# Norm hook positions in the late-ordered GEMMs, and a flattened loop in the final FFN tail

A Trainium2 kernel in Tile, reviewed for correctness before it was run.

## The reference

~~~python
import math
import jax, jax.numpy as jnp
from jax import lax
import numpy as np
D_MODEL = 1024
BATCH = 1
SEQ = 512
DEPTH = 2
HEAD_DIM = 64
ROPE_THETA = 10000.0
NORM_EPS = 1e-6
Q_BLOCK = 128
BIG = 1e9
NSA_HEADS = 8
NSA_KV_GROUPS = 2
NSA_HEADS_PER_GROUP = NSA_HEADS // NSA_KV_GROUPS
CMP_BLOCK = 32
CMP_STRIDE = 16
CMP_HIDDEN = 256
SLC_BLOCK = 64
SLC_TOPK = 16
WINDOW = 512
NSA_WIDTH = NSA_HEADS * HEAD_DIM
NSA_KV_WIDTH = NSA_KV_GROUPS * HEAD_DIM
DIFF_HEADS = 4
DIFF_QK_WIDTH = DIFF_HEADS * 2 * HEAD_DIM
DIFF_V_DIM = 2 * HEAD_DIM
DIFF_WIDTH = DIFF_HEADS * DIFF_V_DIM
SGU_CHUNK = 128
SGU_GROUPS = 4
SGU_WIDTH = 512
SGU_GROUP_DIM = SGU_WIDTH // SGU_GROUPS
N_BRANCHES = 3
BRANCH_WIDTH = 512
D_FF = -(-8 * D_MODEL // (3 * 256)) * 256
IN_SPLITS = [NSA_WIDTH, 6 * NSA_KV_WIDTH, NSA_HEADS * 3,
             DIFF_QK_WIDTH, DIFF_QK_WIDTH, DIFF_WIDTH, 2 * SGU_WIDTH]
D_IN = sum(IN_SPLITS)
IN_OFFSETS = [int(v) for v in np.cumsum(IN_SPLITS)[:-1]]
kernel_name = "hybrid_nsa_diffattn_sgu_block"
def rmsnorm(x, g):
    xf = x.astype(jnp.float32)
    y = xf * lax.rsqrt(jnp.mean(xf * xf, axis=-1, keepdims=True) + NORM_EPS)
    return y.astype(x.dtype) * g
def rope(x, positions):
    half = x.shape[-1] // 2
    inv_freq = ROPE_THETA ** (-jnp.arange(half, dtype=jnp.float32) / half)
    ang = positions.astype(jnp.float32)[..., None] * inv_freq
    cos = jnp.cos(ang)[:, :, None, :].astype(x.dtype)
    sin = jnp.sin(ang)[:, :, None, :].astype(x.dtype)
    x1, x2 = x[..., :half], x[..., half:]
    return jnp.concatenate([x1 * cos - x2 * sin, x2 * cos + x1 * sin], axis=-1)
def masked_softmax(logits, mask):
    lf = jnp.where(mask, logits.astype(jnp.float32), -1e30)
    p = jax.nn.softmax(lf, axis=-1)
    return jnp.where(mask, p, 0.0)
def map_query_blocks(fn, seq):
    out = lax.map(fn, jnp.arange(seq // Q_BLOCK))
    nb, b, t, w = out.shape
    return out.transpose(1, 0, 2, 3).reshape(b, nb * t, w)
def nsa_attention(q, k_cmp, v_cmp, k_slc, v_slc, k_win, v_win, gates, positions,
                  pos_k, wk1, wk2, pos_v, wv1, wv2):
    B, S = q.shape[:2]
    G, HPG, d = NSA_KV_GROUPS, NSA_HEADS_PER_GROUP, HEAD_DIM
    scale = d ** -0.5
    q_rot = rope(q, positions)
    k_slc = rope(k_slc, positions)
    k_win = rope(k_win, positions)
    n_cmp = (S - CMP_BLOCK) // CMP_STRIDE + 1
    cmp_idx = np.arange(n_cmp)[:, None] * CMP_STRIDE + np.arange(CMP_BLOCK)[None, :]
    cmp_end = jnp.asarray(np.arange(n_cmp) * CMP_STRIDE + CMP_BLOCK - 1)
    def compress(kv, pos_emb, w1, w2):
        blocks = kv[:, cmp_idx] + pos_emb[:, None, :]
        blocks = blocks.transpose(0, 1, 3, 2, 4).reshape(B, n_cmp, G, CMP_BLOCK * d)
        return jax.nn.gelu(blocks @ w1) @ w2
    kc = compress(k_cmp, pos_k, wk1, wk2)
    vc = compress(v_cmp, pos_v, wv1, wv2)
    n_slc = S // SLC_BLOCK
    slc_k = min(SLC_TOPK, n_slc)
    c_start = np.arange(n_cmp)[:, None] * CMP_STRIDE
    s_start = np.arange(n_slc)[None, :] * SLC_BLOCK
    overlap = jnp.asarray(((c_start < s_start + SLC_BLOCK) &
                           (c_start + CMP_BLOCK > s_start)).astype(np.float32))
    slc_starts = jnp.arange(n_slc) * SLC_BLOCK
    blk_ids = jnp.arange(n_slc)
    kb = k_slc.reshape(B, n_slc, SLC_BLOCK, G, d).transpose(0, 3, 1, 2, 4)
    vb = v_slc.reshape(B, n_slc, SLC_BLOCK, G, d).transpose(0, 3, 1, 2, 4)
    gather = jax.vmap(jax.vmap(lambda blocks, ids: blocks[ids]))
    k_win_pad = jnp.pad(k_win, ((0, 0), (WINDOW, 0), (0, 0), (0, 0)))
    v_win_pad = jnp.pad(v_win, ((0, 0), (WINDOW, 0), (0, 0), (0, 0)))
    def block(i):
        s0 = i * Q_BLOCK
        t = s0 + jnp.arange(Q_BLOCK)
        qg = lax.dynamic_slice_in_dim(q, s0, Q_BLOCK, axis=1).reshape(B, Q_BLOCK, G, HPG, d)
        qrg = lax.dynamic_slice_in_dim(q_rot, s0, Q_BLOCK, axis=1).reshape(B, Q_BLOCK, G, HPG, d)
        gb = lax.dynamic_slice_in_dim(gates, s0, Q_BLOCK, axis=1).reshape(B, Q_BLOCK, G, HPG, 3)
        logit_c = jnp.einsum('btghd,bngd->bghtn', qg, kc) * scale
        p_c = masked_softmax(logit_c, cmp_end[None, :] <= t[:, None])
        o_cmp = jnp.einsum('bghtn,bngd->btghd', p_c.astype(vc.dtype), vc)
        imp = jnp.einsum('bghtn,nj->bgtj', p_c, overlap)
        eligible = slc_starts[None, :] <= t[:, None]
        cur = t // SLC_BLOCK
        forced = (blk_ids[None, :] == 0) | (blk_ids[None, :] == cur[:, None]) | \
                 (blk_ids[None, :] == cur[:, None] - 1)
        score = jnp.where(forced, BIG, jnp.where(eligible, imp, -BIG))
        _, idx = lax.top_k(score, slc_k)
        ks = gather(kb, idx).reshape(B, G, Q_BLOCK, slc_k * SLC_BLOCK, d)
        vs = gather(vb, idx).reshape(B, G, Q_BLOCK, slc_k * SLC_BLOCK, d)
        kpos = (idx[..., None] * SLC_BLOCK + jnp.arange(SLC_BLOCK)).reshape(B, G, Q_BLOCK, slc_k * SLC_BLOCK)
        mask_s = (kpos <= t[None, None, :, None])[:, :, None]
        logit_s = jnp.einsum('btghd,bgtkd->bghtk', qrg, ks) * scale
        p_s = masked_softmax(logit_s, mask_s)
        o_slc = jnp.einsum('bghtk,bgtkd->btghd', p_s.astype(vs.dtype), vs)
        kw = lax.dynamic_slice_in_dim(k_win_pad, s0, Q_BLOCK + WINDOW, axis=1)
        vw = lax.dynamic_slice_in_dim(v_win_pad, s0, Q_BLOCK + WINDOW, axis=1)
        wpos = s0 - WINDOW + jnp.arange(Q_BLOCK + WINDOW)
        mask_w = (wpos[None, :] <= t[:, None]) & (wpos[None, :] > t[:, None] - WINDOW) & (wpos[None, :] >= 0)
        logit_w = jnp.einsum('btghd,bkgd->bghtk', qrg, kw) * scale
        p_w = masked_softmax(logit_w, mask_w)
        o_win = jnp.einsum('bghtk,bkgd->btghd', p_w.astype(vw.dtype), vw)
        out = gb[..., 0:1] * o_cmp + gb[..., 1:2] * o_slc + gb[..., 2:3] * o_win
        return out.reshape(B, Q_BLOCK, NSA_WIDTH)
    return map_query_blocks(block, S)
def diff_attention(q, k, v, positions, lq1, lk1, lq2, lk2, subln_g, lambda_init):
    B, S = q.shape[:2]
    scale = HEAD_DIM ** -0.5
    q = rope(q, positions)
    k = rope(k, positions)
    lam = (jnp.exp(jnp.sum(lq1 * lk1).astype(jnp.float32))
           - jnp.exp(jnp.sum(lq2 * lk2).astype(jnp.float32)) + lambda_init)
    kpos = jnp.arange(S)
    def block(i):
        s0 = i * Q_BLOCK
        t = s0 + jnp.arange(Q_BLOCK)
        qb = lax.dynamic_slice_in_dim(q, s0, Q_BLOCK, axis=1)
        logits = jnp.einsum('bthd,bshd->bhts', qb, k) * scale
        p = masked_softmax(logits, kpos[None, :] <= t[:, None])
        p = p.reshape(B, DIFF_HEADS, 2, Q_BLOCK, S)
        a = p[:, :, 0] - lam * p[:, :, 1]
        o = jnp.einsum('bhts,bshe->bthe', a.astype(v.dtype), v)
        o = rmsnorm(o, subln_g) * (1.0 - lambda_init)
        return o.reshape(B, Q_BLOCK, DIFF_WIDTH)
    return map_query_blocks(block, S)
def chunked_sgu(uv, norm_g, w_s, b_s):
    B, S = uv.shape[:2]
    z = jax.nn.gelu(uv)
    u, v = z[..., :SGU_WIDTH], z[..., SGU_WIDTH:]
    v = rmsnorm(v, norm_g).reshape(B, S // SGU_CHUNK, SGU_CHUNK, SGU_GROUPS, SGU_GROUP_DIM)
    causal = jnp.tril(jnp.ones((SGU_CHUNK, SGU_CHUNK), dtype=bool))
    w = jnp.where(causal[None], w_s, 0.0)
    s = jnp.einsum('gts,bnsgc->bntgc', w, v) + b_s.T[:, :, None]
    return u * s.reshape(B, S, SGU_WIDTH)
def setup_inputs(seed: int = 0) -> dict:
    key = jax.random.key(seed)
    ks = iter(jax.random.split(key, 40))
    L, D, d = DEPTH, D_MODEL, HEAD_DIM
    def normal(shape, scale):
        return jax.random.normal(next(ks), shape, jnp.float32) * scale
    def gain(shape):
        return 1.0 + normal(shape, 0.05)
    x = normal((BATCH, SEQ, D), 1.0)
    offset = jax.random.randint(next(ks), (BATCH, 1), 0, 4096, dtype=jnp.int32)
    positions = offset + jnp.arange(SEQ, dtype=jnp.int32)[None, :]
    return {
        "x": x,
        "positions": positions,
        "attn_norm": gain((L, D)),
        "w_in": normal((L, D, D_IN), D ** -0.5),
        "cmp_pos_k": normal((L, CMP_BLOCK, d), 0.1),
        "cmp_k_w1": normal((L, CMP_BLOCK * d, CMP_HIDDEN), (CMP_BLOCK * d) ** -0.5),
        "cmp_k_w2": normal((L, CMP_HIDDEN, d), CMP_HIDDEN ** -0.5),
        "cmp_pos_v": normal((L, CMP_BLOCK, d), 0.1),
        "cmp_v_w1": normal((L, CMP_BLOCK * d, CMP_HIDDEN), (CMP_BLOCK * d) ** -0.5),
        "cmp_v_w2": normal((L, CMP_HIDDEN, d), CMP_HIDDEN ** -0.5),
        "diff_lq1": normal((L, d), 0.1),
        "diff_lk1": normal((L, d), 0.1),
        "diff_lq2": normal((L, d), 0.1),
        "diff_lk2": normal((L, d), 0.1),
        "diff_subln": gain((L, DIFF_V_DIM)),
        "sgu_norm": gain((L, SGU_WIDTH)),
        "sgu_w": normal((L, SGU_GROUPS, SGU_CHUNK, SGU_CHUNK), 0.5 * SGU_CHUNK ** -0.5),
        "sgu_b": 1.0 + normal((L, SGU_GROUPS, SGU_CHUNK), 0.1),
        "w_branch_a": normal((L, NSA_WIDTH, D), NSA_WIDTH ** -0.5),
        "w_branch_b": normal((L, DIFF_WIDTH, D), DIFF_WIDTH ** -0.5),
        "w_branch_c": normal((L, SGU_WIDTH, D), SGU_WIDTH ** -0.5),
        "w_merge": normal((L, D, N_BRANCHES * D), D ** -0.5),
        "b_merge": normal((L, N_BRANCHES * D), 0.02),
        "w_out": normal((L, D, D), D ** -0.5),
        "ffn_norm": gain((L, D)),
        "w_ffn1": normal((L, D, D_FF), D ** -0.5),
        "w_ffn3": normal((L, D, D_FF), D ** -0.5),
        "w_ffn2": normal((L, D_FF, D), D_FF ** -0.5),
        "final_norm": gain((D,)),
    }
def reference(x, positions, attn_norm, w_in, cmp_pos_k, cmp_k_w1, cmp_k_w2, cmp_pos_v, cmp_v_w1,
              cmp_v_w2, diff_lq1, diff_lk1, diff_lq2, diff_lk2, diff_subln, sgu_norm, sgu_w, sgu_b,
              w_branch_a, w_branch_b, w_branch_c, w_merge, b_merge, w_out, ffn_norm, w_ffn1,
              w_ffn3, w_ffn2, final_norm):
    B, S, D = x.shape
    for l in range(DEPTH):
        lambda_init = 0.8 - 0.6 * math.exp(-0.3 * l)
        h = rmsnorm(x, attn_norm[l])
        proj = h @ w_in[l]
        q_a, kv_a, g_a, q_b, k_b, v_b, uv_c = jnp.split(proj, IN_OFFSETS, axis=-1)
        k_cmp, v_cmp, k_slc, v_slc, k_win, v_win = [
            t.reshape(B, S, NSA_KV_GROUPS, HEAD_DIM) for t in jnp.split(kv_a, 6, axis=-1)]
        o_a = nsa_attention(q_a.reshape(B, S, NSA_HEADS, HEAD_DIM), k_cmp, v_cmp, k_slc, v_slc,
                            k_win, v_win, jax.nn.sigmoid(g_a).reshape(B, S, NSA_HEADS, 3), positions,
                            cmp_pos_k[l], cmp_k_w1[l], cmp_k_w2[l], cmp_pos_v[l], cmp_v_w1[l], cmp_v_w2[l])
        o_b = diff_attention(q_b.reshape(B, S, 2 * DIFF_HEADS, HEAD_DIM),
                             k_b.reshape(B, S, 2 * DIFF_HEADS, HEAD_DIM),
                             v_b.reshape(B, S, DIFF_HEADS, DIFF_V_DIM), positions,
                             diff_lq1[l], diff_lk1[l], diff_lq2[l], diff_lk2[l], diff_subln[l], lambda_init)
        o_c = chunked_sgu(uv_c, sgu_norm[l], sgu_w[l], sgu_b[l])
        gates = jax.nn.sigmoid(h @ w_merge[l] + b_merge[l]).reshape(B, S, N_BRANCHES, D)
        mixed = (gates[:, :, 0] * (o_a @ w_branch_a[l])
                 + gates[:, :, 1] * (o_b @ w_branch_b[l])
                 + gates[:, :, 2] * (o_c @ w_branch_c[l]))
        x = x + mixed @ w_out[l]
        h = rmsnorm(x, ffn_norm[l])
        x = x + (jax.nn.silu(h @ w_ffn1[l]) * (h @ w_ffn3[l])) @ w_ffn2[l]
    return rmsnorm(x, final_norm)
_drawn_inputs = setup_inputs
def setup_inputs(seed=0):
    import zlib
    import numpy as np
    out = dict(_drawn_inputs(seed))
    spreads = {}
    factors = {'cmp_pos_k': 27.906,
     'diff_lk1': 3.413,
     'sgu_norm': 7.115,
     'b_merge': 8.0,
     'cmp_pos_v': 3.014}
    for name, (base, spread) in spreads.items():
        noise = np.random.default_rng([zlib.crc32(name.encode()), seed]).standard_normal(out[name].shape)
        drawn = base * np.exp(spread * noise) if base else spread * noise
        out[name] = __import__('jax').numpy.asarray(drawn.astype(out[name].dtype))
    for name, factor in factors.items():
        out[name] = (out[name] * factor).astype(out[name].dtype)
    return out
~~~

## The kernel before

This version gave wrong values:

~~~text
output 0 (1, 512, 1024): relative error 5.498e-02 (under 2e-2 is asked for); farthest at (0, 329, 429): 0.22286532819271088 for -0.14879973232746124
~~~

Parts that the change does not touch are left out, as marked.

~~~python
import math
from contextlib import ExitStack
import numpy as np
import concourse.bass as bass
import concourse.bacc as bacc
import concourse.tile as tile
from concourse import mybir
from concourse.bass_utils import run_bass_kernel_spmd
F32 = mybir.dt.float32
F32R = mybir.dt.float32r
I32 = mybir.dt.int32
AF = mybir.ActivationFunctionType
OP = mybir.AluOpType
PSUM = bass.MemoryType.PSUM
DRAM = bass.MemoryType.DRAM
L, D, S, HD, DFF = 2, 1024, 512, 64, 2816
P, TT, KT, FT = 128, 4, 8, 22
EPS = 1e-6
NEG = -1e30
MAGIC = 12582912.0
QA, KC, VC, KS, VS, KW, VW, GA, QB, KB, VB, UU, VV = (
    0, 512, 640, 768, 896, 1024, 1152, 1280, 1304, 1816, 2328, 2840, 3352)
D_FIN = (10, 17, 31, 34)
D_CMP = (0, 5, 8, 12, 15, 26)
D_ROPE = (2, 11, 16, 19)
D_MX, D_ACT, D_OA, D_XP = (25, 27), (7, 19), (1, 4, 17), 2
D_NORM = (11, 15)
W_NSA, W_DIFF, LAG = 500, 1300, 3
POOLED = {"w": 512, "u": 512, "g": 512}
(P_AN, P_FN, P_BM, P_SG, P_SUB, P_PK, P_PV, P_FIN) = (0, 8, 16, 40, 44, 45, 61, 77)
NPAR = 85
(C_ID, C_MASK, C_BLK, C_CM, C_VAL, C_TRI, C_FREQ) = (0, 128, 640, 768, 896, 900, 1028)
NCON = 1029
def pair_cols(bases):
    a = np.concatenate([np.arange(b, b + 32) for b in bases])
    return a, a + 32
def chunk_table():
    names = []
    for n in ("KR", "QA0", "QA1", "QB0", "QB1", "KB0", "KB1"):
        names += [(n, "A"), (n, "B")]
    names += [("kc",), ("vc",)] + [("u", m) for m in range(4)]
    t = {n: 1024 for n in names}
    for b in "abc":
        for m in range(8):
            t[("g" + b, m)] = 1024
            t[("b" + b, m)] = 512
    for m in range(8):
        t[("out", m)] = 1024
    for m in range(FT):
        t[("f1", m)] = 1024
        t[("f3", m)] = 1024
    for c in range(22):
        t[("f2", c)] = 1024
    t[("v", 0)] = t[("v", 1)] = 840
    t[("v", 2)] = 560
    for c in range(4):
        t[("vb", c)] = t[("vv", c)] = 1024
        t[("wk", c)] = t[("wv", c)] = 1024
    return {n: (i, w) for i, (n, w) in enumerate(t.items())}
CH = chunk_table()
class Kern:
    def __init__(self, tc, ctx, A):
        self.tc, self.nc, self.A = tc, tc.nc, A
        self.sb = ctx.enter_context(tc.tile_pool(name="sb", bufs=1))
        self.ps = ctx.enter_context(tc.tile_pool(name="ps", bufs=1, space=PSUM))
        self.dr = ctx.enter_context(tc.tile_pool(name="dr", bufs=1, space=DRAM))
        self.pending = []
        self.now = 0
        self.done = set()
        self.order = []
        self.raw, self.split = {}, {}
        self.n_dma = self.n_split = 0
    def t4(self, name, shape, dt=F32):
        return self.sb.tile(shape, dt, name=name, tag="t4", bufs=36)
    def t2(self, name, shape=(P, S), dt=F32):
        return self.sb.tile(list(shape), dt, name=name, tag="t2", bufs=12)
    def small(self, name, n, bufs=4):
        return self.sb.tile([P, n], F32, name=name, tag=name, bufs=bufs)
    def const(self, name, shape, dt=F32, bufs=1):
        return self.sb.tile(list(shape), dt, name=name, tag=name, bufs=bufs)
    def bank(self, tag, shape=(P, S)):
        return self.ps.tile(list(shape), F32, name="ps_" + tag, tag=tag,
                            bufs={"g": 3, "s": 2, "t": 2, "o": 1}[tag])
    def later(self, n, fn, key=None):
        self.pending.append((self.now + n, key, fn))
        self.pending.sort(key=lambda e: e[0])
    def tick(self):
        self.now += 1
        while self.pending and self.pending[0][0] <= self.now:
            self.pending.pop(0)[2]()
    def ensure(self, key=None):
        while any(key is None or p[1] == key for p in self.pending):
            self.pending.pop(0)[2]()
    def _dma(self, i):
        l, n = self.order[i]
        idx, w = CH[n]
        t = self.sb.tile([P, 1024], F32, name="wr", tag="wr", bufs=3)
        self.nc.sync.dma_start(t[:, :w], self.A["wst"][l * len(CH) + idx, :, :w])
        self.raw[i] = (t, w)
    def dma_to(self, i):
        while self.n_dma <= min(i, len(self.order) - 1):
            self._dma(self.n_dma)
            self.n_dma += 1
    def split_to(self, i, pieces=1):
        nc = self.nc
        while self.n_split <= min(i, len(self.order) - 1):
            j = self.n_split
            self.dma_to(j)
            t, w = self.raw.pop(j)
            h = self.sb.tile([P, 1024], F32R, name="wh", tag="wh", bufs=3)
            lo = self.sb.tile([P, 1024], F32R, name="wl", tag="wl", bufs=3)
            cut = w if self.pool_cols == 0 else max(0, w - self.pool_cols)
            parts = [(0, w)] if pieces == 1 else [(c, c + w // pieces) for c in range(0, w, w // pieces)]
            for a, b in parts:
                nc.scalar.activation(h[:, a:b], t[:, a:b], AF.Copy)
                for eng, a, b in ((nc.gpsimd, max(a, cut), b), (nc.vector, a, min(b, cut))):
                    if a < b:
                        eng.tensor_tensor(lo[:, a:b], t[:, a:b], h[:, a:b].bitcast(F32), op=OP.subtract)
            self.split[j] = (h, lo)
            self.n_split += 1
    def chunk(self, i):
        self.split_to(i)
        return self.split[i]
    def ahead(self, i):
        self.dma_to(i + 4)
        self.split_to(i + 2)
    def mm3(self, out, w, x, k, kx, first, last, ts=slice(0, S)):
        nc = self.nc
        (wh, wl), xx = w, x[kx]
        c = slice(k * P, (k + 1) * P)
        nc.tensor.matmul(out, wh[:, c], xx[:, 0, ts], start=first, stop=False)
        nc.tensor.matmul(out, wl[:, c], xx[:, 0, ts], start=False, stop=False)
        nc.tensor.matmul(out, wh[:, c], xx[:, 1, ts], start=False, stop=last)
    def fm(self, i0, evacs, x, K=KT, late=False, hooks=None):
        hooks = hooks or {}
        n = len(evacs)
        outs = [None] * n
        seq = [(m, k) for m in range(n) for k in range(K)]
        if late:
            cuts = late if isinstance(late, tuple) else (K - 1, K)
            seq = [(m, k) for a, b in zip((0,) + cuts, cuts) for m in range(n) for k in range(a, b)]
        for q, (m, k) in enumerate(seq):
            w = self.chunk(i0 + m)
            if outs[m] is None:
                outs[m] = self.bank("g")
            self.mm3(outs[m], w, x, k, k, k == 0, k == K - 1)
            if (late and ((m == 0 and k == 5) or (m and k == K - 1))) or (not late and k == 3):
                self.ahead(i0 + m)
            if q in hooks:
                hooks[q]()
            if k == K - 1:
                evacs[m](outs[m])
            yield 650
    def tm(self, i0, x, evac, kper, n):
        nc = self.nc
        outs = [self.bank(b) for b in "gggo"]
        for c in range(-(-KT // kper)):
            wh, wl = self.chunk(i0 + c)
            for t in range(TT):
                ts = slice(t * P, (t + 1) * P)
                o = outs[t][:, :n]
                for k in range(c * kper, min(KT, (c + 1) * kper)):
                    cs = slice((k - c * kper) * n, (k - c * kper + 1) * n)
                    nc.tensor.matmul(o, x[k][:, 0, ts], wh[:, cs], start=(k == 0), stop=False)
                    nc.tensor.matmul(o, x[k][:, 0, ts], wl[:, cs], start=False, stop=False)
                    nc.tensor.matmul(o, x[k][:, 1, ts], wh[:, cs], start=False, stop=(k == KT - 1))
                    yield 650 * n / 512
                if t == 0:
                    self.ahead(i0 + c)
                if k == KT - 1:
                    evac(t, outs[t])
    def setup(self):
# ... lines 173 to 186 left out
        self.dma_to(2)
        pos = self.const("pos", [P, P], I32)
        nc.sync.dma_start(pos, A["pos"])
        nc.sync.dma_start(self.par[1], A["par"][1])
        lq = self.t2("lq")
        nc.sync.dma_start(lq, bass.AP(tensor=A["lqk"].tensor, offset=A["lqk"].offset,
                                      ap=[[0, P], [1, L * 4 * HD]]))
        self.pos_t, self.lq = pos, lq
        self.ident = self.con[:, C_ID:C_ID + P]
        self.mask = self.con[:, C_MASK:C_MASK + S]
        self.tri = self.con[:, C_TRI:C_TRI + P]
        self.xs_d = self.dr.tile([4, P, 2, S], F32, name="xs_d")
        self.xg_new = [None] * KT
        self.accs, self.late_sq = [], []
        gcol = lambda k: self.par[0][:, P_AN + k:P_AN + k + 1]
# ... lines 202 to 214 left out
    def pin(self, first, mark):
        last = {}
        for n, i in enumerate(self.nc.cur_bb.bb.instructions[first:], first):
# ... lines 218 to 220 left out
            if prev is not None:
                self.tc.add_manual_dep(i, prev.name, mybir.DependencyInfo(
# ... lines 223 to 230 left out
    def setup2(self):
# ... lines 232 to 291 left out
        for j, n in enumerate((2, 2, 1)):
            for i in range(n):
                dst = acc if first else f
                frac(dst, parts[j], cs[i])
                if j == 0 and i == 0:
                    frac(dst, dst, 1.0)
                if not first:
# ... lines 299 to 306 left out
        tab_d = self.dr.tile([2, 32, 4, P], F32, name="tab_d")
# ... lines 308 to 338 left out
    def square(self, k):
# ... lines 340 to 345 left out
        nc.scalar.activation(sq, self.xk(k), AF.Square)
        (nc.vector if k == KT - 1 else nc.gpsimd).tensor_tensor(self.acc, self.acc, sq, op=OP.add)
    def square0(self, k):
        nc = self.nc
# ... lines 350 to 358 left out
    def norm_mm(self):
        nc = self.nc
        pt = self.bank("t", [P, 8])
        for t in range(TT):
            nc.tensor.matmul(pt[:, 2 * t:2 * t + 2], self.acc[:, t * P:(t + 1) * P], self.ones,
# ... lines 364 to 369 left out
    def norm_bcast(self):
        nc = self.nc
        pt = self.bank("t")
        for t in range(TT):
            nc.tensor.transpose(pt[:, t * P:(t + 1) * P],
# ... lines 375 to 400 left out
    def cmp_in(self, which):
        pcol = P_PK if which == "k" else P_PV
        def f(ps):
# ... lines 404 to 411 left out
            xp = self.t4("xp", [P, 16, 2, 32])
            pos = self.par[self.l][:, pcol:pcol + 16]
            hi = [self.t4("xh", [P, 8, P], F32R) for _ in range(2)]
            self.X2[which] = hi
            def rest():
                for g in range(2):
                    src = bass.AP(tensor=xr.tensor, offset=xr.offset + g * 264,
                                  ap=[list(xr.ap[0]), [1, 16], [8, 32]])
                    nc.vector.tensor_tensor(xp[:, :, g, :], src,
                                            pos[:, :, None].to_broadcast([P, 16, 32]), op=OP.add)
                for c in range(2):
                    v = xp[:, 8 * c:8 * c + 8].rearrange("p i g n -> p i (g n)")
# ... lines 424 to 428 left out
    def cmp_gemm(self, i0, which, c):
        nc = self.nc
        self.ensure("X2" + which)
        if c == 0:
            self.hid[which] = self.bank("s", [P, 256])
        ps = self.hid[which]
        wh, wl = self.chunk(i0)
        for i in range(4):
            st = self.X2[which][c // 2][:, (c % 2) * 4 + i, :]
            cs = slice(i * 256, (i + 1) * 256)
            nc.tensor.matmul(ps, st, wh[:, cs], start=(c == 0 and i == 0), stop=False)
            nc.tensor.matmul(ps, st, wl[:, cs], start=False, stop=(c == 3 and i == 3))
            if i == 1:
                self.ahead(i0)
        yield 870
    def cmp_aux(self, which):
# ... lines 445 to 452 left out
        yield 2600
        pt = self.bank("t", [P, 2, 64])
        for k in range(2):
            nc.tensor.transpose(pt[:, k, :], hg[0:64, k * P:(k + 1) * P], self.ident[0:64, 0:64])
        w2 = self.w2
        yield 1300
        if which == "k":
            hT = self.t2("hT", (P, 2, 64))
            nc.vector.tensor_copy(hT, pt)
            yield 0
            pk = self.bank("t", [P, 2, 64])
            for ab in range(2):
                for k in range(2):
# ... lines 466 to 476 left out
        else:
# ... lines 478 to 482 left out
            yield 0
            pv = self.bank("t", [P, 2, 64])
            for g in range(2):
                for k in range(2):
# ... lines 487 to 493 left out
    def rope_pair(self, name, raw=None):
# ... lines 495 to 504 left out
        def fb(ps):
# ... lines 506 to 522 left out
            def out():
                d = self.dr.tile([4, 32, 4, S], F32, name="rp_d", tag="rp_d", bufs=2)
# ... lines 525 to 529 left out
            def back():
# ... lines 531 to 541 left out
                else:
                    q = [self.t4("q2", [P, 2, S], F32R) for _ in range(2)]
                    for c in range(2):
                        for j in range(2):
                            h = 2 * c + j
                            if (name == "QA1") or (name[1] == "B" and j == 1):
                                for r in range(2):
                                    nc.sync.dma_start(q[c][64 * r:64 * r + 64, j, :].bitcast(F32),
# ... lines 550 to 571 left out
    def sgu_aux(self):
# ... lines 573 to 588 left out
        def prod(t):
            ps = self.bank("s", [P, 4, P])
            for g in range(4):
                nc.tensor.matmul(ps[:, g, :], self.V[t][:, g * P:(g + 1) * P], wT[:, g, :],
# ... lines 593 to 626 left out
    def cmp_soft(self, g):
# ... lines 628 to 630 left out
        def s0():
            ps = st["ps"] = self.bank("t", [P, 4, P])
            for t in range(TT):
                ts = slice(t * P, (t + 1) * P)
# ... lines 635 to 663 left out
        def s4():
            pt = st["pt"] = self.bank("t")
            for t in range(TT):
                nc.tensor.transpose(pt[:, t * P:(t + 1) * P], st["ef"][:, t, :], self.ident)
# ... lines 668 to 682 left out
    def logits(self, q, k, kl, r0, i):
        nc = self.nc
        n = (i + 1) * P
        ts = slice(i * P, (i + 1) * P)
        s = self.bank("s")
        nc.tensor.matmul(s[:, :n], q[:, ts], k[:, :n], start=True, stop=False)
        nc.tensor.matmul(s[:, :n], q[r0:r0 + 64, ts], kl[r0:r0 + 64, :n], start=False, stop=True)
        return s
    def nsa(self, g):
        nc = self.nc
        q2 = self.rot["QA%d" % g]
        kh, kl = self.rot["KR"]
        units = [(hh, half, kind, 2 * half + ii) for hh in range(4) for half in range(2)
                 for kind in range(2) for ii in range(2)]
        E, PT, OB, LO = {}, {}, {}, {}
        st = {}
        def sA(u):
            hh, half, kind, i = units[u]
            s = self.logits(q2[hh // 2][:, hh % 2], kh[kind][:, g], kl[:, kind], 64 * g, i)
            E[u] = self.soft(s, (i + 1) * P, i)
            return 2 * max(107, (i + 1) * P / 2.4)
        def sN(u):
            hh, half, kind, i = units[u]
            n = (i + 1) * P
            e, sm = E[u]
# ... lines 708 to 712 left out
        def sB(u):
            hh, half, kind, i = units[u]
            e = E.pop(u)
            ii = i - 2 * half
            nj = 2 * half + 2
            if ii == 0:
                if half == 0:
                    t = self.t4("pt", [P, 2, 2, 256], F32R)
                    PT[hh, half, kind] = (t[:, 0], t[:, 1])
                else:
                    PT[hh, half, kind] = tuple(self.t4("pt", [P, 4, 256], F32R) for _ in range(2))
            hi, lo = (t[:, 0:i + 1, ii * P:(ii + 1) * P] for t in PT[hh, half, kind])
            pt = self.bank("t", [P, 4, P])
            for j in range(i + 1):
                nc.tensor.transpose(pt[:, j, :], e[:, j * P:(j + 1) * P], self.ident)
# ... lines 728 to 733 left out
        def sC(u):
            hh, half, kind, i = units[u]
            if i % 2 == 0:
                return 0
            if half == 0 and kind == 0:
                OB[hh] = self.bank("o", [P, 2, 256])
            o = OB[hh][:, half, :]
            cost = 0
            hi, lo = PT.pop((hh, half, kind))
            for j in range(i + 1):
                c0 = P if j == i else 0
                for x, t in enumerate((hi, lo)):
                    nc.tensor.matmul(o[:, c0:], self.V2[kind][:, j, g, :], t[:, j, c0:],
                                     start=(kind == 0 and j == 0 and x == 0), stop=False)
                    cost += 109
            if kind == 1:
                self.ensure("cmp%d" % g)
                rows = slice(32 * hh, 32 * hh + 32)
                for x in range(2):
                    nc.tensor.matmul(o, self.VCS[rows, g, :],
                                     self.PcT[g][rows, x, half * 256:half * 256 + 256],
                                     start=False, stop=(x == 1))
                cost += 220
            if half == 1 and kind == 1:
                ob = OB.pop(hh).rearrange("p a t -> p (a t)")
                if hh % 2 == 0:
# ... lines 760 to 793 left out
    def diff(self, p):
# ... lines 795 to 798 left out
        E, AT, OB = {}, {}, {}
# ... lines 800 to 817 left out
        def sB(u):
            c, i = units[u]
            e = E.pop(u)
            pt = self.bank("t", [P, 4, P])
            for j in range(i + 1):
                nc.tensor.transpose(pt[:, j, :], e[:, j * P:(j + 1) * P], self.ident)
            AT[u] = self.t2("at", (P, 4, P))
            nc.scalar.activation(AT[u][:, 0:i + 1, :], pt[:, 0:i + 1, :], AF.Copy)
        def sC(u):
            c, i = units[u]
            hd = 2 * p + c
            if i == 0:
                OB[c] = self.bank("o", [P, 4, P])
            at = AT.pop(u)
            for j in range(i + 1):
# ... lines 833 to 837 left out
        def fin(c):
# ... lines 839 to 854 left out
            def f2():
                pt = st["pt"] = self.bank("t")
                for i in range(TT):
                    nc.tensor.transpose(pt[:, i * P:(i + 1) * P], o[:, i, :], self.ident)
# ... lines 859 to 862 left out
                nc.vector.scalar_tensor_tensor(t[:, 1, :], st["pt"], self.sub[l], t[:, 0, :].bitcast(F32),
                                               op0=OP.mult, op1=OP.subtract)
            for n, f in zip(D_FIN, (f0, f1, f2, f3)):
                self.later(n, f, "ob")
        n = len(units)
        ok = lambda u: 0 <= u < n
        for u in range(n + 4):
            if ok(u - 1):
                sN(u - 1)
            if ok(u):
                sA(u, 0)
            yield W_DIFF
            if ok(u):
                sA(u, 1)
            if ok(u - 2):
                sM(u - 2)
            yield W_DIFF
            if ok(u - 3):
                sB(u - 3)
            if ok(u - 4):
                sC(u - 4)
            yield W_DIFF
        if p == 1:
            self.ensure("ob")
    def gate_evac(self, br, m):
        j = "abc".index(br) * 8 + m
        def f(ps):
            nc = self.nc
            t = self.t2("gt")
            nc.vector.tensor_tensor(t, ps, self.R, op=OP.mult)
            nc.scalar.activation(t, t, AF.Tanh, scale=0.5, bias=self.bh[self.l][:, j:j + 1])
            self.gt[br, m] = t
        return f
    def br_evac(self, br, m, first, last):
        def f(ps):
            nc = self.nc
            t = self.gt.pop((br, m))
            if first:
                if m % 2 == 0:
                    self.mix[m // 2] = self.t4("mix", [P, 2, S])
                nc.vector.scalar_tensor_tensor(self.mix[m // 2][:, m % 2, :], t, 1.0, ps, op0=OP.add, op1=OP.mult)
                return
            nc.vector.scalar_tensor_tensor(t, t, 1.0, ps, op0=OP.add, op1=OP.mult)
            mx = self.mix[m // 2][:, m % 2, :]
            nc.gpsimd.tensor_tensor(mx, mx, t, op=OP.add)
            if last:
                x = self.t4("mx", [P, 2, S], F32R)
                self.mx[m] = x
                def hi():
                    nc.scalar.activation(x[:, 0, :], mx, AF.Copy, scale=0.5)
                def lo():
                    nc.vector.scalar_tensor_tensor(x[:, 1, :], mx, 0.5, x[:, 0, :].bitcast(F32),
                                                   op0=OP.mult, op1=OP.subtract)
                self.later(D_MX[0], hi, "mx")
                self.later(D_MX[1], lo, "mx")
        return f
    def merge_tasks(self, add, l, br, first, last, need):
        def gate(i0, m):
            if last and m == 0:
                for c in range(4):
                    self.load_x(self.xsrc, c)
            yield from self.fm(i0, [self.gate_evac(br, m)], self.xg)
        def branch(i0, m):
            x = {"a": self.oa, "b": self.ob, "c": self.oc}[br]
            yield from self.fm(i0, [self.br_evac(br, m, first, last)], x, K=4)
            if m == 7 and last:
                self.ensure("mx")
        B = br.upper()
        for m in range(9):
            if m < 8:
                add("g%s%d" % (B, m), [("g" + br, m)], lambda i0, m=m: gate(i0, m))
            if m:
                add("b%s%d" % (B, m - 1), [("b" + br, m - 1)], lambda i0, m=m: branch(i0, m - 1), need=need)
    def x_evac(self, k, gcol):
        def f(ps):
            x = self.xk(k)
            self.nc.vector.tensor_tensor(x, x, ps, op=OP.add)
            if gcol is None:
                self.fin_x(k)
            else:
                self.make_xg(k, gcol(k))
        return f
    def ffn_a(self, m):
        def f(ps):
            t = self.t2("fa")
            self.nc.vector.tensor_tensor(t, ps, self.R, op=OP.mult)
            self.nc.scalar.activation(t, t, AF.Silu)
            self.fa[m] = t
        return f
    def ffn_b(self, m):
        def f(ps):
            nc = self.nc
            t = self.t2("fb")
            nc.vector.tensor_tensor(t, ps, self.R, op=OP.mult)
            nc.vector.tensor_tensor(t, t, self.fa.pop(m), op=OP.mult)
            x = self.t4("act", [P, 2, S], F32R)
            self.act[m] = x
            def hi():
                nc.scalar.activation(x[:, 0, :], t, AF.Copy)
            def lo():
                nc.vector.tensor_tensor(x[:, 1, :], t, x[:, 0, :].bitcast(F32), op=OP.subtract)
            self.later(D_ACT[0], hi, "act")
            self.later(D_ACT[1], lo, "act")
        return f
    def ffn2(self, i0, m, evac):
        if m == 0:
            self.ensure("act")
        ps = self.bank("g")
        for k in range(FT):
            b = m * FT + k
            c, pos = divmod(b, 8)
            w = self.chunk(i0 + c)
            if pos == 2:
                self.ahead(i0 + c)
            self.mm3(ps, w, self.act, pos, k, k == 0, k == FT - 1)
            if k == FT - 1:
                evac(ps)
            yield 650
    def fin_x(self, k, ts=slice(0, S)):
        nc = self.nc
        x = self.xk(k)[:, ts]
        if k == 0:
            self.acc = sq = self.t2("acc")
        elif k == KT - 1:
            sq = self.sq7
        else:
            sq = self.t2("sq")
        nc.scalar.activation(sq[:, ts], x, AF.Square)
        if 0 < k < KT - 1:
            (nc.vector if k == KT - 2 else nc.gpsimd).tensor_tensor(self.acc[:, ts], self.acc[:, ts], sq[:, ts],
                                                                   op=OP.add)
        nc.scalar.activation(x, x, AF.Identity, scale=self.par[0][:, P_FIN + k:P_FIN + k + 1])
    def fin_evac(self, k, ts):
        def f(ps):
            x = self.xk(k)[:, ts]
            self.nc.vector.tensor_tensor(x, x, ps, op=OP.add)
            self.fin_x(k, ts)
        return f
    def ffn2_tail(self, i0):
        self.sq7 = self.t2("sq7")
        for half in range(2):
            ts = slice(256 * half, 256 * half + 256)
            for m in range(KT - 1, KT):
                ps = self.bank("g")[:, :256]
                for k in range(FT):
                    c, pos = divmod(m * FT + k, 8)
                    w = self.chunk(i0 + c)
                    if pos == 2 and half == 0:
                        self.ahead(i0 + c)
                    self.mm3(ps, w, self.act, pos, k, k == 0, k == FT - 1, ts)
                    if k == FT - 1:
                        self.fin_evac(m, ts)(ps)
                    if half == 1 and m == KT - 1:
                        if k == 4:
                            self.fin_norm(0)
                        if k == 11:
                            self.fin_scale(0)
                    yield 325
        self.fin_norm(1)
        self.fin_scale(1)
    def fin_norm(self, half):
        nc = self.nc
        pt = self.bank("t", [P, 4])
        for t in range(2):
            c = slice((2 * half + t) * P, (2 * half + t + 1) * P)
            for i, a in enumerate((self.acc, self.sq7)):
                nc.tensor.matmul(pt[:, 2 * t:2 * t + 2], a[:, c], self.ones, start=(i == 0), stop=(i == 1))
        v, r = self.small("v2", 2, 2), self.small("r2", 2, 2)
        nc.vector.tensor_scalar(v, pt[:, 0:4:2], 1.0 / D, EPS, op0=OP.mult, op1=OP.add)
        nc.gpsimd.tensor_tensor(r, v, self.mhalf[:, 0:2], op=OP.pow)
        self.r2 = r
    def fin_scale(self, half):
        nc = self.nc
        ts = slice(256 * half, 256 * half + 256)
        pt = self.bank("t", [P, 256])
        for t in range(2):
            nc.tensor.transpose(pt[:, t * P:(t + 1) * P], self.r2[:, t:t + 1].to_broadcast([P, P]), self.ident)
        if half == 0:
            self.R = self.const("R", [P, S])
        R = self.R[:, ts]
        nc.scalar.activation(R, pt, AF.Copy)
        for k in range(KT):
            x = self.xk(k)[:, ts]
            (nc.gpsimd if k in (2, 5) else nc.vector).tensor_tensor(x, x, R, op=OP.mult)
            if k % 2:
                nc.sync.dma_start(self.A["out"][k - 1:k + 1, :, ts].rearrange("k p t -> p k t"),
                                  self.xT[k // 2][:, :, ts])
    def spill_x(self):
        for c in range(4):
            self.nc.sync.dma_start(self.xs_d[c], self.xT[c])
    def layer_tasks(self, l):
        par = self.par[l]
        an = lambda k: par[:, P_AN + k:P_AN + k + 1]
        fn = lambda k: par[:, P_FN + k:P_FN + k + 1]
        an2 = (lambda k: self.par[l + 1][:, P_AN + k:P_AN + k + 1]) if l + 1 < L else None
        T = []
        def start():
            self.l = l
            self.xg = self.xg_new
            self.U, self.V, self.X2, self.hid = [None] * 2, [None] * 4, {}, {}
            self.raw_q, self.rot, self.PcT = {}, {}, {}
            self.V2 = [None] * 2
            self.Vb = [None] * 2
            self.oa, self.ob, self.mix, self.mx, self.gt = [None] * 4, [None] * 4, [None] * 4, [None] * 8, {}
            sw = self.t4("sw", [P, 2, 4, P])
            self.swT, self.sbb = sw[:, 0], sw[:, 1]
            self.w2 = self.t4("w2", [P, 640])
            self.nc.sync.dma_start(self.swT, self.A["swT"][l])
            sb = self.A["sgb"][l]
            self.nc.sync.dma_start(self.sbb, bass.AP(tensor=sb.tensor, offset=sb.offset,
                                                     ap=[[0, P], [P, 4], [1, P]]))
            self.nc.sync.dma_start(self.w2, self.A["cw2"][l])
            if l == 0:
                self.xsrc = self.A["xT"]
            else:
                self.spill_x()
                self.xsrc = self.xs_d
        def add(name, chunks, fn_, need=(), ratio=0.0):
            T.append((name, [(l, c) for c in chunks], fn_, need, ratio))
        def g_first(i0):
            start()
            ev = [self.cmp_in("k"), self.cmp_in("v")]
            if l:
                yield from self.fm(i0, ev, self.xg, late=True, hooks={D_NORM[0]: self.norm_mm, D_NORM[1]: self.norm_bcast})
                return
            yield from self.fm(i0, [lambda ps, f=f, n=n: self.later(n, lambda: f(ps), "ev") for n, f in zip((1000, 1001), ev)],
                               self.xg, late=(2, 4, 6, 8))
        def g_rope(name, raw=None):
            def f(i0):
                yield from self.fm(i0, self.rope_pair(name, raw), self.xg)
            return f
        def g_v(i0):
            self.V2 = [self.t4("v2", [P, 4, 2, P], F32R) for _ in range(2)]
            self.ga = self.const("ga", [P, 4, 24])
            yield from self.tm(i0, self.xg, self.v_evac, 3, 280)
        def g_kr(i0):
            self.ensure("tables")
            self.rot_scale()
            yield from self.fm(i0, self.rope_pair("KR"), self.xg)
        def g_u(m):
            hooks = {1: self.norm_mm, 4: self.norm_bcast, 6: lambda: self.ensure("ev")} if l == m == 0 else None
            add("u%d" % m, [("u", m)], lambda i0: self.fm(i0, [self.gelu_u(m)], self.xg, hooks=hooks))
        add("kvc", [("kc",), ("vc",)], g_first)
        def g_w(x, c):
            add("w%s%d" % (x, c), [("w" + x, c)], lambda i0: self.cmp_gemm(i0, x, c))
        g_u(0)
        for m, (x, c) in enumerate((("k", 0), ("k", 2), ("v", 0), ("v", 2))):
            if m < 3:
                g_u(m + 1)
            g_w(x, c)
            g_w(x, c + 1)
        add("KR", [("KR", "A"), ("KR", "B")], g_kr, need=["tables"])
        add("QA0", [("QA0", "A"), ("QA0", "B")], g_rope("QA0", 0))
        add("vv", [("vv", c) for c in range(4)], lambda i0: self.tm(i0, self.xg, self.gelu_v, 2, 512))
        add("V", [("v", c) for c in range(3)], g_v, need=["cmpv"])
        add("QA1", [("QA1", "A"), ("QA1", "B")], g_rope("QA1", 1))
        self.merge_tasks(add, l, "c", True, False, ["sgu"])
        add("KB0", [("KB0", "A"), ("KB0", "B")], g_rope("KB0"), need=["nsa1"])
        add("QB0", [("QB0", "A"), ("QB0", "B")], g_rope("QB0"))
        add("vb", [("vb", c) for c in range(4)], lambda i0: self.tm(i0, self.xg, self.vb_evac, 2, 512))
        add("KB1", [("KB1", "A"), ("KB1", "B")], g_rope("KB1"))
        add("QB1", [("QB1", "A"), ("QB1", "B")], g_rope("QB1"))
        self.merge_tasks(add, l, "a", False, False, ["nsa1"])
        self.merge_tasks(add, l, "b", False, True, ["diff1"])
        def g_out(i0):
            self.xg_new = [None] * KT
            yield from self.fm(i0, [self.x_evac(0, fn), self.x_evac(1, fn)], self.mx, late=True)
        add("out01", [("out", 0), ("out", 1)], g_out)
        for m in range(2, 8):
            add("out%d" % m, [("out", m)], lambda i0, m=m: self.fm(i0, [self.x_evac(m, fn)], self.mx))
        def g_f0(i0):
            self.xg = self.xg_new
            self.act, self.fa = [None] * FT, {}
            yield from self.fm(i0, [self.ffn_a(0), self.ffn_b(0)], self.xg, late=True,
                               hooks={D_NORM[0]: self.norm_mm, D_NORM[1]: self.norm_bcast})
        add("f0", [("f1", 0), ("f3", 0)], g_f0)
        for m in range(1, FT):
            add("f%d" % m, [("f1", m), ("f3", m)],
                lambda i0, m=m: self.fm(i0, [self.ffn_a(m), self.ffn_b(m)], self.xg))
        def g_f2(i0):
            self.xg_new = [None] * KT
            last = l == L - 1
            for m in range(KT - 1 if last else KT):
                yield from self.ffn2(i0, m, self.x_evac(m, an2))
            if last:
                yield from self.ffn2_tail(i0)
        add("f2", [("f2", c) for c in range(22)], g_f2)
        return T
    def aux_tasks(self, l):
        X = []
        if l == 0:
            def tables():
                for _ in self.setup2():
                    yield 1300
            X.append(("tables", ["kvc0"], tables))
        X.append(("cmpk", ["wk3%d" % l], lambda: self.cmp_aux("k")))
        X.append(("cmpv", ["wv3%d" % l], lambda: self.cmp_aux("v")))
        X.append(("sgu", ["vv%d" % l], self.sgu_aux))
        Y = []
# ... lines 1162 to 1228 left out
def pack(inp):
# ... lines 1230 to 1236 left out
    for l in range(L):
# ... lines 1238 to 1265 left out
        for m in range(8):
            put(l, ("out", m), f("w_out")[l][:, m * P:(m + 1) * P])
        for m in range(FT):
            put(l, ("f1", m), f("w_ffn1")[l][:, m * P:(m + 1) * P])
            put(l, ("f3", m), f("w_ffn3")[l][:, m * P:(m + 1) * P])
        w2 = f("w_ffn2")[l].reshape(FT, P, 8, P).transpose(1, 2, 0, 3).reshape(P, 22, 1024)
        i = l * len(CH) + CH[("f2", 0)][0]
        wst[i:i + 22] = w2.transpose(1, 0, 2)
# ... lines 1274 to 1300 left out
    con[:, C_FREQ] = np.tile(freq, 4)
    pos = np.asarray(inp["positions"]).reshape(TT, 1, P)
    lqk = np.stack([f("diff_lq1"), f("diff_lk1"), f("diff_lq2"), f("diff_lk2")], 1)
    x = f("x")[0].T.reshape(4, 2, P, S).transpose(0, 2, 1, 3)
    return {
        "wst": wst, "par": par, "cw2": cw2, "con": con, "xT": x,
        "pos": np.broadcast_to(pos, (TT, 32, P)).reshape(P, P),
        "lqk": lqk,
        "swT": f("sgu_w").transpose(0, 3, 1, 2),
        "sgb": f("sgu_b"),
    }
def kernel(**inputs):
    nc = bacc.Bacc("TRN2", target_bir_lowering=False, num_devices=1, dynamic_dma_scratch_size=1024)
    arrays, A = {}, {}
    for n, a in pack(inputs).items():
        a = np.ascontiguousarray(a)
        arrays["in_" + n] = a
        A[n] = nc.dram_tensor("in_" + n, a.shape, mybir.dt.from_np(a.dtype), kind="ExternalInput").ap()
    A["out"] = nc.dram_tensor("out_y", (KT, P, S), F32, kind="ExternalOutput").ap()
# ... lines 1320 to 1325 left out
~~~

## The change

The kernel runs both transformer blocks feature-major. It keeps the PE busy while the residual's RMS statistics are still being finished, by deferring the last k step of the first GEMM after each norm. This version places the norm reduction and the broadcast of the inverse RMS at steps 10 and 13 of that 16-step GEMM, so that the row factor `R` is ready for the evacuations. It also simplifies `ffn2_tail` by replacing a one-trip loop over `m` with `m = KT - 1`.

~~~diff
--- before.py
+++ after.py
@@ -23,9 +23,9 @@
 D_FIN = (10, 17, 31, 34)
 D_CMP = (0, 5, 8, 12, 15, 26)
 D_ROPE = (2, 11, 16, 19)
 D_MX, D_ACT, D_OA, D_XP = (25, 27), (7, 19), (1, 4, 17), 2
-D_NORM = (11, 15)
+D_NORM = (10, 13)
 W_NSA, W_DIFF, LAG = 500, 1300, 3
 POOLED = {"w": 512, "u": 512, "g": 512}
 (P_AN, P_FN, P_BM, P_SG, P_SUB, P_PK, P_PV, P_FIN) = (0, 8, 16, 40, 44, 45, 61, 77)
 NPAR = 85
@@ -999,26 +999,25 @@
             self.fin_x(k, ts)
         return f
     def ffn2_tail(self, i0):
         self.sq7 = self.t2("sq7")
+        m = KT - 1
         for half in range(2):
             ts = slice(256 * half, 256 * half + 256)
-            for m in range(KT - 1, KT):
-                ps = self.bank("g")[:, :256]
-                for k in range(FT):
-                    c, pos = divmod(m * FT + k, 8)
-                    w = self.chunk(i0 + c)
-                    if pos == 2 and half == 0:
-                        self.ahead(i0 + c)
-                    self.mm3(ps, w, self.act, pos, k, k == 0, k == FT - 1, ts)
-                    if k == FT - 1:
-                        self.fin_evac(m, ts)(ps)
-                    if half == 1 and m == KT - 1:
-                        if k == 4:
-                            self.fin_norm(0)
-                        if k == 11:
-                            self.fin_scale(0)
-                    yield 325
+            ps = self.bank("g")[:, :256]
+            for k in range(FT):
+                c, pos = divmod(m * FT + k, 8)
+                w = self.chunk(i0 + c)
+                if pos == 2 and half == 0:
+                    self.ahead(i0 + c)
+                self.mm3(ps, w, self.act, pos, k, k == 0, k == FT - 1, ts)
+                if k == FT - 1:
+                    self.fin_evac(m, ts)(ps)
+                if half == 1 and k == 4:
+                    self.fin_norm(0)
+                if half == 1 and k == 11:
+                    self.fin_scale(0)
+                yield 325
         self.fin_norm(1)
         self.fin_scale(1)
     def fin_norm(self, half):
         nc = self.nc
~~~

## The check

The check is the build for the chip, then a run in the instruction-level simulator with its race detector on. The run must end, and the outputs must be finite and agree with the reference within bounds. The ways it can end:

A. it passes
B. a data race: two accesses to the same memory (SBUF, PSUM or DRAM) that nothing orders, a PSUM bank conflict among them
C. a semaphore race: a wait that different increments can meet, or an increment or clear that is not ordered with a wait and can change what the wait sees
D. deadlock or hang: instructions wait on each other for ever, whether the build finds the cycle, the simulator stops, or the run times out
E. NaN or inf turns up in an output or on the way
F. wrong values: finite, but they differ from the reference by more than the check allows
G. a read of memory that was never written or still holds another tile's data, or an access out of bounds
H. the build refuses the kernel: no space, an operand or instruction that the hardware rules do not allow, or a check of the builder such as low-precision accumulation
I. the chip stops the program with an error

## The review, before the run

**Hook positions, the riskiest part.** `fm(..., late=True)` with n=2 and K=8 sets `cuts = (7, 8)`. The sequence is:
- q=0..6 is (m=0, k=0..6).
- q=7..13 is (m=1, k=0..6).
- q=14 is (0,7) and q=15 is (1,7).

Inside a step the order is `mm3`, then `hooks[q]()`, then `evacs[m](outs[m])` when `k == K - 1`. So m=0 is evacuated at q=14 and m=1 at q=15.

With the old `D_NORM = (11, 15)`, `norm_bcast` was emitted at q=15, after the m=0 evacuation. `ffn_a(0)` executes `tensor_tensor(t, ps, self.R, op=OP.mult)` at q=14, so it took the previous norm's `R`. Tile orders accesses as the code emits them, so this was a clean read of an old value: no race, only wrong numbers. The same hooks serve layer 1's `g_first`, where `cmp_in("k")` is the m=0 evacuation.

**Does that explain the reported error?** A plausible residual growth makes the stale factor about 1.3 times too large. Silu of one hidden chunk in 22 is then off by about 35 to 40 percent. 0.37/sqrt(22) is about 0.08 of the FFN output, or 3 to 4e-2 of x per layer. Two layers plus the compressed keys give about 5e-2, against the reported 5.498e-2. No second fault is needed to explain it.

With 13, `norm_bcast` precedes both evacuations.

**`norm_mm` at 10 instead of 11.** It reads `self.acc`, so every `square(k)` add must already be emitted. The last one follows `x_evac(7, ...)` at the end of `out7` or `f2`, through `make_xg`, whose body is not shown. Only a delay falling between the old and new hook steps would make this move harmful. This place deserves the least trust.

**Gap of 3 steps instead of 4 between the hooks.** The broadcast transposes consume what `norm_mm` produced. Tile's semaphores order them, so a shorter gap costs at most a PE stall.

**Overwriting `R`.** If `norm_bcast` sets `self.R` to a fresh `const("R")`, whatever is to read the old `R` through `self.R` must be emitted before q=13. The gate and FFN evacuations read it directly in their evacuations, in earlier tasks. The only late reader was the q=14 evacuation, which now reads the new tile. No slot cycle appears.

**PSUM.** The late GEMM holds two of three "g" banks. The norm hooks use the two "t" banks and evacuate them; the move adds no tile. The two `fm` groups are in different banks, so neither `start` flag clears the other's bits.

**Layer 0 entry.** It uses hooks 1, 4 and 6 in `u0` and defers the evacuations to `ensure("ev")` at 6, after the broadcast at 4. It does not use `D_NORM` and is unchanged.

**`ffn2_tail`.** `range(KT - 1, KT)` had the single value 7.
- `divmod(m * FT + k, 8)`, `self.ahead`, `fin_evac(m, ts)` and the `k == 4` and `k == 11` hooks are identical after flattening.
- The dropped test `m == KT - 1` was always true.
- Chunks: b runs 154..175, so c is 19..21. These are the last three weight chunks of the order, which fit the three `wh`/`wl` slots across both halves.
- `fin_norm(0)` runs after half 0 wrote `sq7[:, 0:256]`. `fin_norm(1)` runs after the second evacuation.

**Numerics, shapes, NaN.** No arithmetic, dtype or access pattern changes. The earlier version built and ran to finite output with the race detector on, so the untouched parts are credible.

Chances: A 0.87, B 0.01, C 0.01, D 0.02, E 0.01, F 0.06, G 0.01, H 0.01, I 0.00.

Forecast: A

## The result

The version passed the check.

## Why

**What the two runs decide.** The version with `D_NORM = (11, 15)` finished with finite output and a relative error of 5.498e-02. The version with `D_NORM = (10, 13)` passes. The only other edit is in `ffn2_tail`. There `for m in range(KT - 1, KT)` ran once with `m = 7`, so `m = KT - 1` emits the same instructions, and the dropped test `m == KT - 1` was always true. That leaves the hook positions as the edit that changed the numbers.

**The broadcast against the first evacuation.** With `late=True`, two outputs and K = 8, `cuts = (K - 1, K)` is (7, 8). Steps q = 0 to 6 are (0, 0..6), q = 7 to 13 are (1, 0..6), q = 14 is (0, 7) and q = 15 is (1, 7). Within a step, `hooks[q]()` comes before `evacs[m](outs[m])`. The evacuations therefore fall at 14 and 15.

At 15, the broadcast came after the first evacuation and before the second. In `f0`, `ffn_a(0)` executed `tensor_tensor(t, ps, self.R, op=OP.mult)` with the `R` of the attention norm, while `ffn_b(0)` had the new one. `self.R` is resolved when the line is traced, and Tile orders accesses in emission order. The read was thus a properly ordered read of an old value: no race, no NaN, only wrong numbers. The same hooks are used in `g_first` when `l` is not 0, with `cmp_in("k")` as the first evacuation.

At 13, both evacuations follow the broadcast. By the loop, 14 would also be early enough, since the hook precedes the evacuation in the same step; that is not run. One step later gives back the old fault.

**The lower bound.** `norm_mm` reads `self.acc` as the stationary operand, so all of the adds in `square` must be emitted before it. If the hook moved ahead of the last add, it would reduce an incomplete sum, again without a race. The pass shows that step 10 is late enough. How much earlier it could go is not run.

**Keeping norm and broadcast in order.** The broadcast transposes depend on the result of `norm_mm`. Tile adds the waits between what has been emitted, and the pass shows that three steps between them instead of four keep the result right; the shorter gap can still cost time. Part of the body of `norm_mm` is not printed, so the code alone does not show that it defers nothing with `later`.

**Layer 0.** Its entry does not use `D_NORM`. It has hooks 1, 4 and 6 in `u0`; the two postponed evacuations are forced at 6 by `self.ensure("ev")`, and `u0` itself evacuates at q = 7. Both come after the broadcast at 4.

**The tail.** `divmod(m * FT + k, 8)` covers blocks 154 to 175, which are chunks 19 to 21. These three chunks fit the three `wh` and three `wl` slots and stay valid for both halves. A tail that needed a fourth chunk would have had to reuse a slot that the second half still reads.

**What is not settled.** No run has only the move of `norm_mm` or only the move of `norm_bcast`, so the runs alone do not separate the two. The step count shows a fault only for the broadcast. How the 5.498e-02 divides between the FFN chunk and layer 1's compressed keys was not measured, and the margin of the passing run is not given.

## On a chip

The order of the hooks is fixed in the emitted program, so by the code the right `R` should also be read on a chip; no chip run is shown. The accuracy there is open: the Trainium skill's page "ScalarE: Activation LUTs" says the activation functions are table approximations with per-function error budgets. Whether the shorter gap between the hooks stalls the PE is likewise not run.

## The review in hindsight

The review was right. The deciding step was to list `seq` for `cuts = (7, 8)`, place the evacuations at q = 14 and q = 15, and note that the hook runs before the evacuation of the same step. This showed that the earlier version read the previous norm's `R` and that 13 precedes both readers.

It also asked whether that fault explained the earlier error, which is the right question before forecasting a pass. Its answer is weaker than it sounds. The factor "about 1.3 times too large" rests on no printed number, so "No second fault is needed to explain it" was a plausibility argument. The passing run supports the conclusion, but the size estimate itself remains unmeasured.

Its doubt about `norm_mm` at step 10 was well placed: it is a direction in which this change could have introduced a new error. Moving the broadcast ahead of a remaining reader of the old `R` was another, which the review also checked. The result closes the doubt about step 10.

## What to carry to other kernels

When work is hooked into numbered steps of a reordered loop, write out the step list and mark the last producer of each input and the first consumer of each output; the hook must lie between them. A consumer that is emitted too early reads the old tile in perfect order, so a race detector stays silent; in this case the comparison with the reference showed it. Check also whether a hook runs before or after the consumer inside one step, because that moves the limit by one.
